# A change to a kernel

A Trainium2 kernel in Tile. Each change is traced through the code before it is run; then its result is given, and at the end why.

## The inputs

From the reference program:

~~~python
D_MODEL = 1024
BATCH = 1
SEQ = 1024
DEPTH = 1
SSM_EXPAND = 2
SSM_D_INNER = SSM_EXPAND * D_MODEL
SSM_HEAD_DIM = 64
SSM_HEADS = SSM_D_INNER // SSM_HEAD_DIM
SSM_GROUPS = 4
SSM_HEADS_PER_GROUP = SSM_HEADS // SSM_GROUPS
SSM_D_STATE = 128
SSM_CONV = 4
SSM_CHUNK = 128
SSM_BC_DIM = SSM_GROUPS * SSM_D_STATE
SSM_CONV_DIM = SSM_D_INNER + 2 * SSM_BC_DIM
SSM_NORM_GROUP = SSM_D_INNER // SSM_GROUPS
SSM_DT_MIN = 0.001
SSM_DT_MAX = 0.1
LRU_WIDTH = 1280
LRU_BLOCKS = 10
LRU_BLOCK = LRU_WIDTH // LRU_BLOCKS
LRU_CONV = 4
LRU_C = 8.0
FFN_HIDDEN = -(-8 * D_MODEL // (3 * 256)) * 256
RMS_EPS = 1e-6
N_GATES = 2 * D_MODEL
IN_PROJ_DIM = N_GATES + SSM_D_INNER + SSM_CONV_DIM + SSM_HEADS + 2 * LRU_WIDTH
IN_SPLITS = (
    N_GATES,
    N_GATES + SSM_D_INNER,
    N_GATES + SSM_D_INNER + SSM_CONV_DIM,
    N_GATES + SSM_D_INNER + SSM_CONV_DIM + SSM_HEADS,
    N_GATES + SSM_D_INNER + SSM_CONV_DIM + SSM_HEADS + LRU_WIDTH,
)
~~~

The reference program's inputs, by name, type and shape:

~~~text
x: float32 [1, 1024, 1024]
norm1_w: float32 [1, 1024]
w_in: float32 [1, 1024, 9760]
b_branch_gate: float32 [1, 2048]
ssm_conv_w: float32 [1, 4, 3072]
ssm_conv_b: float32 [1, 3072]
ssm_dt_bias: float32 [1, 32]
ssm_a_log: float32 [1, 32]
ssm_d: float32 [1, 32]
ssm_norm_w: float32 [1, 2048]
w_out_ssm: float32 [1, 2048, 1024]
lru_conv_w: float32 [1, 4, 1280]
lru_conv_b: float32 [1, 1280]
lru_w_r: float32 [1, 10, 128, 128]
lru_b_r: float32 [1, 1280]
lru_w_i: float32 [1, 10, 128, 128]
lru_b_i: float32 [1, 1280]
lru_lambda: float32 [1, 1280]
w_out_lru: float32 [1, 1280, 1024]
w_out: float32 [1, 1024, 1024]
norm2_w: float32 [1, 1024]
w_ffn_in: float32 [1, 1024, 5632]
w_ffn_out: float32 [1, 2816, 1024]
norm_f_w: float32 [1024]
~~~

## The kernel

This version passes the check below. Parts that the changes do not touch are left out, as marked.

~~~python
from contextlib import ExitStack
import concourse.bass as bass
import concourse.tile as tile
from concourse import mybir
from concourse.masks import make_identity
from concourse._compat import with_exitstack
F32 = mybir.dt.float32
F32R = mybir.dt.float32r
AF = mybir.ActivationFunctionType
ALU = mybir.AluOpType
PSUM = bass.MemoryType.PSUM
DRAM = bass.MemoryType.DRAM
P = 128
D = 1024
T = 1024
H = T // 2
KD = D // P
# ... lines 18 to 21 left out
NCH = T // P
DIN = 2048
NLRU = 10
LRUW = NLRU * P
FF = 2816
NFF = FF // P
# ... lines 28 to 34 left out
C_LX = 7200
C_LG = 8480
PJ_GATE = 0
PJ_Z = 16
PJ_X = 32
PJ_B = 48
PJ_C = 52
PJ_LX = 56
PJ_LG = 66
PARAM_SIZES = dict(
    n1=8, gb=16, cw=24 * 4, cb=24, dsk=16, snw=16, lcw=10 * 4, lcb=10, lbr=10, lbi=10, lam=10, n2=8, nf=8,
)
PARAM_OFF = {}
_o = 0
for _k, _n in PARAM_SIZES.items():
    PARAM_OFF[_k] = _o
    _o += _n
# ... lines 52 to 58 stand in the diff
    nc = tc.nc
    V, S, G, PE = nc.vector, nc.scalar, nc.gpsimd, nc.tensor
    const = ctx.enter_context(tc.tile_pool(name="const", bufs=1))
    wpool = ctx.enter_context(tc.tile_pool(name="wpool", bufs=2, reuse_waits="tile"))
    dram = ctx.enter_context(tc.tile_pool(name="dram", bufs=1, space=DRAM))
    def load(dst, src):
        nc.sync.dma_start(out=dst, in_=src)
    def store(dst, src):
        nc.sync.dma_start(out=dst, in_=src)
    pinned = {}
    def pin(ins):
        e = ins.ins.engine
        if e in pinned:
            tc.add_manual_dep(
                ins.ins,
                pinned[e],
                mybir.DependencyInfo(mybir.DependencyClass.NoSync, mybir.DependencyReason.DATA),
                reason="order",
            )
        pinned[e] = ins.ins.name
    def split(hi, lo, src):
        S.copy(hi, src)
        V.tensor_tensor(lo, src, hi.bitcast(F32), op=ALU.subtract)
    def split_scaled(hi, lo, src, col):
# ... lines 83 to 89 stand in the diff
    def x_tiles(g, b):
        return [PJ_X + g * 4 + b * 2 + j for j in range(2)]
# ... lines 92 to 121 stand in the diff
            return
        src, kt = wseq[i]
        raw = wpool.tile([P, kt, P], F32, name="raw", tag="raw", bufs=2)
        hi = wpool.tile([P, kt, P], F32R, name="whi", tag="whi")
        lo = wpool.tile([P, kt, P], F32R, name="wlo", tag="wlo")
        n = kt // parts
        for k in range(0, kt, n):
            load(raw[:, k : k + n], src[:, k : k + n])
            split(hi[:, k : k + n], lo[:, k : k + n], raw[:, k : k + n])
        wready.append((hi, lo))
    def next_w(n=1):
        i = wnext[0]
        wnext[0] = i + 1
        while len(wready) < min(i + 1 + n, wstop[0]):
            prefetch_w()
        w = wready[i]
        wready[i] = None
        return w
    def mm3(ps, wts, xs, ks=None):
        n = len(xs)
        for i in ks if ks is not None else range(n):
            wh, wl = wts(i)
            xh, xl = xs[i]
            PE.matmul(ps, wh, xh, start=i == 0, stop=False)
            PE.matmul(ps, wl, xh, start=False, stop=False)
            PE.matmul(ps, wh, xl, start=False, stop=i == n - 1)
    def rms_scale(dst, sq, ps, scale, eps):
        ps = ps[:, : sq.shape[-1]]
        PE.matmul(ps, ones, sq, start=True, stop=True)
        S.activation(dst, ps, AF.Sqrt, bias=eps, scale=scale)
        V.reciprocal(dst, dst)
    def rms_scale_soon(dst, parts, ps, scale, eps):
        nb = dst.shape[-1] // P
        for b in range(nb):
            for i, sq in enumerate(parts):
                PE.matmul(
# ... lines 158 to 171 left out
    hcol = [slice(0, H), slice(H, T)]
    def unit(pool, dt_=F32R, name="un"):
        return pool.tile([P, 2, H], dt_, name=name, tag="un")
    def act_pair(pool, src):
        u = unit(pool)
        hi, lo = u[:, 0, :], u[:, 1, :]
        split(hi, lo, src)
        return hi, lo
    def temp(name="tm", dt_=F32):
        return tp.tile([P, H], dt_, name=name, tag="tm")
    def load_half(src, name="ld"):
        t_ = temp(name)
        load(t_, src)
        return t_
# ... lines 186 to 188 left out
    def pcol(name, i=0):
        o = PARAM_OFF[name] + i
        return par[:, o : o + 1]
# ... lines 192 to 197 left out
    epst = const.tile([P, 2], F32, name="epst")
    V.memset(epst[:, 0:1], EPS)
    V.memset(epst[:, 1:2], 4.0 * EPS)
    tri = const.tile([P, P], F32, name="tri")
    G.memset(tri, 1.0)
    G.affine_select(out=tri, in_=tri, pattern=[[1, P]], compare_op=ALU.is_ge, fill=0.0, base=0, channel_multiplier=-1)
    ustr = const.tile([P, P], F32, name="ustr")
    G.memset(ustr, 1.0)
    G.affine_select(out=ustr, in_=ustr, pattern=[[-1, P]], compare_op=ALU.is_gt, fill=0.0, base=0, channel_multiplier=1)
    with tc.tile_pool(name="warm", bufs=1, space=PSUM) as wp_:
        wps = wp_.tile([P, P], F32, name="wps")
        for _ in range(WARM):
            PE.matmul(wps, ones, ones, start=True, stop=True)
    half = const.tile([P, 16 + 96 + 24 + 20], F32, name="half")
    hgb = half[:, 0:16]
    hcw = half[:, 16:112]
    hcb = half[:, 112:136]
    hbr = half[:, 136:146]
    hbi = half[:, 146:156]
    for d_, n_ in ((hgb, "gb"), (hcw, "cw"), (hcb, "cb"), (hbr, "lbr"), (hbi, "lbi")):
        V.tensor_scalar_mul(d_, psl(n_), 0.5)
    hb = const.tile([P, 2, NH], F32, name="hb")
    anat = const.tile([P, NH], F32, name="anat")
    lsp = const.tile([P, NLRU], F32, name="lsp")
    cc = const.tile([P, NLRU], F32, name="cc")
    ncc = const.tile([P, NLRU], F32, name="ncc")
    cs_d = dram.tile([2, P, P], F32, name="cs_d")
    ecs_d = dram.tile([2, P, P], F32, name="ecs_d")
# ... lines 226 to 243 stand in the diff
            return pp.tile([P, T], F32, name="pj", tag="pj")
        st_dt = ExitStack()
        dtf = st_dt.enter_context(tc.tile_pool(name="dtp", bufs=1, reuse_waits="tile")).tile([P, T], F32, name="dtf")
        with tc.tile_pool(name="n1p", bufs=1, reuse_waits="tile") as n1p:
            xr = [[n1p.tile([P, H], F32, name=f"xr{h}{k}") for k in range(KD)] for h in range(2)]
            xw = [
                [
                    (n1p.tile([P, H], F32R, name=f"xh{h}{k}"), n1p.tile([P, H], F32R, name=f"xl{h}{k}"))
                    for k in range(KD)
                ]
                for h in range(2)
            ]
            rs1 = [n1p.tile([P, H], F32, name=f"rs1{h}") for h in range(2)]
            for h in range(2):
                for k in range(KD):
                    load(xr[h][k], xT[k, :, hcol[h]])
                    if (h, k) == (0, 3):
                        prefetch_w(2)
            ws = [next_w(0) for _ in range(2)]
            def parts(h, k):
                x, (hi, lo) = xr[h][k], xw[h][k]
                if k % 2:
                    V.tensor_scalar_mul(hi, x, pcol("n1", k))
                else:
                    S.activation(hi, x, AF.Copy, scale=pcol("n1", k))
                V.scalar_tensor_tensor(lo, x, pcol("n1", k), hi.bitcast(F32), op0=ALU.mult, op1=ALU.subtract)
                if k == 0:
                    S.activation(rs1[h], x, AF.Square)
                else:
                    sq = n1p.tile([P, H], F32, name="sq1", bufs=3)
                    S.activation(sq, x, AF.Square)
                    G.tensor_tensor(rs1[h], rs1[h], sq, op=ALU.add)
            def raw_gate(ps, w, h):
                mm3(ps[:, hcol[h]], lambda k: (w[0][:, k, :], w[1][:, k, :]), xw[h])
            def raw_gate_out(i, ps, h):
                gt = n1p.tile([P, H], F32, name="sq1", bufs=3)
                V.tensor_tensor(gt, ps[:, hcol[h]], rs1[h], op=ALU.mult)
                S.activation(gt, gt, AF.Tanh, bias=hgb[:, i : i + 1], scale=0.5)
                store(gate_d[i][:, hcol[h]], gt)
            def normalise(h, ks):
                for k in ks:
                    V.scalar_tensor_tensor(xr[h][k], xr[h][k], pcol("n1", k), rs1[h], op0=ALU.mult, op1=ALU.mult)
                    S.copy(hn[h][k][0], xr[h][k])
# ... lines 287 to 292 stand in the diff
                pss = [proj_tile(), proj_tile(), sp1.tile([P, T], F32, name="pj2", bufs=1)]
                for h in range(2):
                    for k in range(KD):
                        parts(h, k)
                    raw_gate(pss[0], ws[0], h)
                    if h == 1:
                        prefetch_w()
                        scale(0)
                        normalise(0, range(0, 4))
                    raw_gate(pss[1], ws[1], h)
                scale(1)
                for i in range(2):
                    for h in range(2):
                        raw_gate_out(i, pss[i], h)
                normalise(0, range(4, 8))
                w = next_w()
# ... lines 309 to 319 left out
            for i in range(1, 4):
                V.tensor_tensor(stack, stack, ident[:, i * NH : (i + 1) * NH], op=ALU.add)
            wdt = n1p.tile([P, KD, NH], F32, name="wdt")
            load(wdt, w_dt)
            ps = proj_tile()
            for h in range(2):
                for k in range(KD):
                    r = slice(k % 4 * NH, (k % 4 + 1) * NH)
                    PE.matmul(ps[r, hcol[h]], wdt[:, k, :], xr[h][k], start=k < 4, stop=k >= 4)
                S.copy(dtf[:, hcol[h]], ps[:, hcol[h]])
        def project(done):
            wh, wl = next_w()
            ps = proj_tile()
            for h in range(2):
                for q in range(2):
                    mm3(
                        ps[:, hcol[h]],
                        lambda k: (wh[:, k, :], wl[:, k, :]),
                        hn[h],
                        range(q * 4, q * 4 + 4),
                    )
                    if h == 1 and q == 1:
                        done(ps)
                    yield
        def project_now(done):
            for _ in project(done):
                pass
        load(hb, heads.rearrange("a h -> (a h)").partition_broadcast(P).rearrange("p (a h) -> p a h", a=2))
        flat = lambda t_: t_.rearrange("p c h -> p (c h)")
        with tc.tile_pool(name="spp", bufs=1, reuse_waits="tile") as spp, tc.tile_pool(
# ... lines 350 to 405 left out
        def conv(dst, ps, taps, bias):
            S.activation(dst, ps, AF.Identity, bias=bias, scale=taps[3])
            for s in (1, 2, 3):
                pin(
                    V.scalar_tensor_tensor(
                        dst[:, s:], ps[:, : T - s], taps[3 - s], dst[:, s:], op0=ALU.mult, op1=ALU.add
                    )
                )
        with ExitStack() as ssm:
            sp = ssm.enter_context(tc.tile_pool(name="ssm", bufs=2, reuse_waits="tile"))
            sps = ssm.enter_context(tc.tile_pool(name="sps", bufs=1, space=PSUM))
            def conv_silu(dst, ps, ch):
                conv(dst, ps, [hcw[:, ch * 4 + j : ch * 4 + j + 1] for j in range(4)], hcb[:, ch : ch + 1])
                th = sp.tile([P, T], F32, name="th", bufs=1)
                S.activation(th, dst, AF.Tanh)
                V.scalar_tensor_tensor(dst, th, 1.0, dst, op0=ALU.add, op1=ALU.mult)
            xs, zs, bc = {}, {}, {}
            def x_done(f):
                i = f - PJ_X
                k = (i // 4, i % 4 // 2)
                def done(ps):
                    if i % 2 == 0:
                        xs[k] = sp.tile([P, 2, T], F32, name="xs", bufs=4)
                    conv_silu(xs[k][:, i % 2, :], ps, i)
                return done
            def z_done(f):
                i = f - PJ_Z
                def done(ps):
                    z = zs[i] = sp.tile([P, T], F32, name="zs", bufs=3)
                    S.activation(z, ps, AF.Tanh, scale=0.5)
                    V.scalar_tensor_tensor(z, z, 1.0, ps, op0=ALU.add, op1=ALU.mult)
                return done
            def gate_done(f):
                i = f - PJ_GATE
                def done(ps):
                    gt = sp.tile([P, T], F32, name="gt", bufs=1)
                    S.activation(gt, ps, AF.Tanh, bias=hgb[:, i : i + 1], scale=0.5)
                    store(gate_d[i], gt)
                return done
            def b_done(f):
                g = f - PJ_B
                def done(ps):
                    Bf = sp.tile([P, T], F32, name="Bf", bufs=1)
                    conv_silu(Bf, ps, 16 + g)
                    bc[g] = [Bf, None]
# ... lines 451 to 459 left out
            def c_done(f):
                g = f - PJ_C
                def done(ps):
                    Bf = bc[g][0]
                    Cf = sp.tile([P, T], F32, name="Cf")
                    conv_silu(Cf, ps, 20 + g)
                    CBm = sp.tile([P, NCH, P], F32, name="CBm")
                    for q in range(2):
                        cps = sps.tile([P, 4, P], F32, name="tr")
                        for c in range(4):
                            cs_ = slice((q * 4 + c) * P, (q * 4 + c + 1) * P)
                            PE.matmul(cps[:, c, :], Bf[:, cs_], Cf[:, cs_], start=True, stop=True)
                        V.tensor_tensor(
                            CBm[:, q * 4 : q * 4 + 4, :], cps, tri.unsqueeze(1).to_broadcast([P, 4, P]), op=ALU.mult
                        )
                    bc[g] += [Cf, CBm]
# ... lines 476 to 526 left out
            def chunk(g, b, c, St, xdt, xdd, E, ecsb):
                cs_ = slice(c * P, (c + 1) * P)
                x = xs[g, b]
                _, Bt, Cf, _ = bc[g]
# ... lines 531 to 562 left out
                if c > 0:
                    t1 = sp.tile([P, 2, P], F32, name="t1")
# ... lines 565 to 597 left out
            for f in [PJ_B, PJ_C] + x_tiles(0, 0):
                for _ in fill_of(f):
                    pass
            transpose_b(0)
            steps = [(g, b, c) for g in range(NG) for b in range(2) for c in range(NCH)]
            fill, side = iter(()), iter(())
            got = [fetch(*steps[0]), fetch(*steps[1])]
            St = nxt = None
            for i, (g, b, c) in enumerate(steps):
                if c == 0:
                    for _ in fill:
                        pass
                    fs = fills[g, b]
                    fill, nf, done = fill_all(fs), 4 * len(fs), 0
                    if (g, b) == (NG - 1, 1):
                        nf -= 4 * late
                    if i == 0:
                        while done < early:
                            next(fill)
                            done += 1
                        nxt = ahead(*steps[0], got[0][0])
                St = chunk(g, b, c, St, *nxt, got.pop(0)[1])
                if (b, c) == (1, NCH - 1) and g < NG - 1:
                    transpose_b(g + 1)
                if i + 1 < len(steps):
                    nxt = ahead(*steps[i + 1], got[0][0])
                if i + 2 < len(steps):
                    got.append(fetch(*steps[i + 2]))
                while done < (c + 1) * nf // NCH:
                    next(side, None)
                    next(fill)
                    done += 1
                if c == NCH - 1:
                    for _ in side:
                        pass
                    side = gate_and_norm(g, b)
            for _ in fill:
                next(side, None)
# ... lines 636 to 710 stand in the diff
        if first:
            S.activation(acc, src, AF.Square)
        else:
# ... lines 714 to 724 stand in the diff
                ps = bank()
                mm_act(ps, w, yn[h])
                r = res[d][:, h, :]
                if q == 0:
                    S.copy(r, ps)
                else:
# ... lines 731 to 737 stand in the diff
        for h in range(2):
            ps = bank()
            mm3(ps, lambda k: (w[k // 5][0][:, k % 5, :], w[k // 5][1][:, k % 5, :]), yl[h])
            r = res[d][:, h, :]
# ... lines 742 to 904 stand in the diff
        load(res[:, d, :], res_d[d])
    for gi in range(len(FFG) - 1):
        act = acts[gi]
        for d in range(KD):
            w = next_w()
            for h in range(2):
                ps = bank()
                mm_act(ps, w, act[h])
                r = res[:, d, hcol[h]]
                V.tensor_tensor(r, r, ps, op=ALU.add)
            if d == 1 and gi + 1 < len(FFG) - 1:
                acts[gi + 1] = load_group(gi + 1)
# ... lines 917 to 923 stand in the diff
    def w_last(d):
        def wts(k):
            b = d * nk + k
# ... lines 927 to 933 stand in the diff
            rs = acc
            rms_scale(rs, acc, bank(), 1.0 / D, epst[:, 0:1])
        else:
            rs = bank()[:, : t1 - t0]
            rms_scale_soon(rs, [acc, sq], rs, 1.0 / D, epst[:, 0:1])
        for d0, d1 in ((0, 2), (2, 4), (4, 6), (6, 8)):
            for d in range(d0, d1):
                yield
                V.tensor_tensor(res[:, d, c], res[:, d, c], rs, op=ALU.mult)
            store(out[d0:d1, :, c].rearrange("d p t -> p d t"), res[:, d0:d1, c])
    ended = iter(())
    for t0, t1 in ((0, 512), (512, 768), (768, 1024)):
        n = t1 - t0
        h, c = t0 // H, slice(t0 % H, t0 % H + n)
        acc = temp("acc")[:, :n]
        for d in range(KD):
            ps = bank()[:, :n]
            mm3(ps, w_last(d), [(a[:, c], b[:, c]) for a, b in act[h]])
            r = res[:, d, t0:t1]
            V.tensor_tensor(r, r, ps, op=ALU.add)
            if d == 0:
                S.activation(acc, r, AF.Square)
            else:
                sq = temp("sq2")[:, :n]
                S.activation(sq, r, AF.Square)
                if d < KD - 1 or t1 < T:
                    V.tensor_tensor(acc, acc, sq, op=ALU.add)
            S.activation(r, r, AF.Copy, scale=pcol("nf", d))
            if d > 0:
                next(ended, None)
        for _ in ended:
            pass
        ended = finish(t0, t1, acc, sq)
    for _ in ended:
        pass
# ... lines 969 to 974 left out
def _layout(i):
    import numpy as np
    a = {k: np.asarray(v) for k, v in i.items()}
    w_in = a["w_in"][0]
# ... lines 979 to 988 left out
    par = dict(
# ... lines 990 to 995 left out
        lcw=taps(a["lru_conv_w"][0]),
        lcb=_cols(a["lru_conv_b"][0]),
# ... lines 998 to 1000 left out
        n2=_cols(a["norm2_w"][0]),
# ... lines 1002 to 1007 left out
    return dict(
        xT=a["x"][0].T.reshape(KD, P, T),
        w_in=_tiles(w_in, cols),
# ... lines 1011 to 1013 left out
        w_o=_tiles(a["w_out"][0], dcols),
        w_fi=_tiles(a["w_ffn_in"][0], [P * j for j in range(2 * NFF)]),
        w_fo=wfo,
        w_fl=wfo[:, :, FFG[-1][0] :].transpose(0, 2, 1, 3).reshape(-1, 4, P, P).transpose(0, 2, 1, 3).reshape(-1, P, 4 * P),
        lru_w=np.stack([a["lru_w_r"][0], a["lru_w_i"][0]]).transpose(2, 1, 0, 3),
# ... lines 1019 to 1040 left out
~~~

## The check

Each version is built for the chip and then run in the instruction-level simulator with its race detector on. The run must end, and the outputs must be finite and agree with the reference within bounds. A version can fail by a data race, a semaphore race, a deadlock, NaN or inf, wrong values, a read of memory that it has not written, or a refusal by the build. The simulator fills memory that was never written with NaN and refuses most reads of bytes that still belong to an earlier tile. Tile gives a tile its slot at its first write; tiles of one tag take their slots in the order in which the code first writes them, while other ready work may be reordered; a deadlock over slots is found when the kernel is built.

## Change 1, to the kernel above

~~~diff
--- before.py
+++ after.py
@@ -52,7 +52,7 @@
 NPARAM = _o
 WARM = 12
 NTMP = 13
-NUNIT = 29
+NUNIT = 30
 FFG = ((0, 6), (6, 12), (12, 17), (17, 22))
 @with_exitstack
 def hybrid_block(ctx, tc, xT, w_in, w_dt, w_os, w_ol, w_o, w_fi, w_fo, w_fl, lru_w, params, heads, out):
@@ -83,7 +83,7 @@
         S.activation(hi, src, AF.Copy, scale=col)
         V.scalar_tensor_tensor(lo, src, col, hi.bitcast(F32), op0=ALU.mult, op1=ALU.subtract)
     raw_gates = 4
-    last_gates = 2
+    direct_gates = 2
     early = 6
     late = 2
     order = [PJ_GATE + i for i in range(raw_gates)]
@@ -92,30 +92,33 @@
     def z_tiles(g, b):
         return [PJ_Z + g * 4 + b * 2 + j for j in range(2)]
     fills = {}
-    gate_next = raw_gates
     order += [PJ_B, PJ_C] + x_tiles(0, 0)
     for g in range(NG):
-        n = 2 if g < 2 else 1
-        fills[g, 0] = x_tiles(g, 1) + z_tiles(g, 0) + [PJ_GATE + gate_next + i for i in range(n)]
-        gate_next += n
+        fills[g, 0] = x_tiles(g, 1) + z_tiles(g, 0)
         if g < NG - 1:
             fills[g, 1] = [PJ_B + g + 1, PJ_C + g + 1] + x_tiles(g + 1, 0) + z_tiles(g, 1)
         else:
-            fills[g, 1] = z_tiles(g, 1) + [PJ_GATE + i for i in range(gate_next, 16 - last_gates)]
+            fills[g, 1] = z_tiles(g, 1) + [PJ_GATE + raw_gates + i for i in range(direct_gates)]
         order += fills[g, 0] + fills[g, 1]
-    for j in range(NLRU):
-        order += [PJ_LX + j, PJ_LG + j]
-    order += [PJ_GATE + i for i in range(16 - last_gates, 16)]
+    order += [PJ_LX, PJ_LG]
+    gpairs = [(PJ_GATE + i, PJ_GATE + i + 1) for i in range(raw_gates + direct_gates, 16, 2)]
+    ppairs = []
+    for j in range(1, NLRU):
+        ppairs.append((PJ_LX + j, PJ_LG + j))
+        if j % 2 == 0:
+            ppairs.append(gpairs.pop(0))
+    ppairs += gpairs
     wseq = [(w_in[f], KD) for f in order]
+    wstop = [len(wseq)]
     wseq += [(w_os[d, q], 8) for q in range(2) for d in range(KD)]
     wseq += [(w_ol[d, :, 5 * q : 5 * q + 5], 5) for d in range(KD) for q in range(2)]
-    wseq += [(w_o[d], KD) for h in range(2) for d in range(KD)]
+    wo_order = [list(range(KD)), [4, 5, 6, 7, 0, 1, 2, 3]]
+    wseq += [(w_o[d], KD) for h in range(2) for d in wo_order[h]]
     wseq_out = len(wseq)
     for k0, k1 in FFG[:-1]:
         wseq += [(w_fo[d, :, k0:k1], k1 - k0) for d in range(KD)]
     wready = []
     wnext = [0]
-    wstop = [wseq_out]
     def prefetch_w(parts=1):
         i = len(wready)
         if i == wstop[0]:
@@ -226,18 +229,24 @@
     gate_d = [dram.tile([P, T], F32, name=f"gate_d{i}") for i in range(16)]
     yn_d = [dram.tile([P, T], F32, name=f"yn_d{i}") for i in range(16)]
     yl_d = [dram.tile([P, T], F32, name=f"yl_d{i}") for i in range(NLRU)]
+    hn_d = [dram.tile([P, T], F32, name=f"hn_d{k}") for k in range(KD)]
     res_d = [dram.tile([P, T], F32, name=f"res_d{i}") for i in range(KD)]
     act_d = [dram.tile([P, T], F32, name=f"act_d{i}") for i in range(NFF)]
-    with ExitStack() as st1:
+    st_hn, st1, st_pp = ExitStack(), ExitStack(), ExitStack()
+    if True:
+        hnp = st_hn.enter_context(tc.tile_pool(name="hnp", bufs=1, reuse_waits="tile", side="right"))
         cst = st1.enter_context(tc.tile_pool(name="cst", bufs=1, reuse_waits="tile", side="right"))
+        hnq = st1.enter_context(tc.tile_pool(name="hnq", bufs=1, reuse_waits="tile", side="right"))
         dt = cst.tile([P, NCH, NH], F32, name="dt")
         cs = cst.tile([P, NCH, NH], F32, name="cs")
         dec = cst.tile([P, NCH, NH], F32, name="dec")
         etot = cst.tile([P, NCH, NH], F32, name="etot")
-        hnp = st1.enter_context(tc.tile_pool(name="hnp", bufs=1, reuse_waits="tile", side="right"))
-        pp = st1.enter_context(tc.tile_pool(name="pp", bufs=2, space=PSUM))
+        pp = st_pp.enter_context(tc.tile_pool(name="pp", bufs=2, space=PSUM))
         hn = [
-            [(hnp.tile([P, H], F32R, name=f"hnh{h}{k}"), hnp.tile([P, H], F32R, name=f"hnl{h}{k}")) for k in range(KD)]
+            [
+                tuple((hnq if h == 1 and k < 4 else hnp).tile([P, H], F32R, name=f"hn{x}{h}{k}") for x in "hl")
+                for k in range(KD)
+            ]
             for h in range(2)
         ]
         def proj_tile():
@@ -287,6 +296,7 @@
                     (V if k % 2 else G).tensor_tensor(
                         hn[h][k][1], xr[h][k], hn[h][k][0].bitcast(F32), op=ALU.subtract
                     )
+                    store(hn_d[k][:, hcol[h]], xr[h][k])
             def scale(h):
                 rms_scale_soon(rs1[h], [rs1[h]], sp1.tile([P, H], F32, name="nps"), 1.0 / D, epst[:, 0:1])
             with tc.tile_pool(name="sps1", bufs=2, space=PSUM) as sp1:
@@ -636,75 +646,209 @@
                 next(side, None)
             for _ in side:
                 pass
-        tp = ctx.enter_context(tc.tile_pool(name="tp", bufs=NTMP, reuse_waits="tile"))
-        ar0 = ctx.enter_context(tc.tile_pool(name="ar0", bufs=8, reuse_waits="tile"))
-        with tc.tile_pool(name="lru", bufs=1, reuse_waits="tile", side="right") as lp, tc.tile_pool(
-            name="lps", bufs=2, space=PSUM
-        ) as lps:
-            u_, gl_ = {}, {}
-            def lx_done(j):
-                def done(ps):
-                    u = lp.tile([P, T], F32, name="u", bufs=2)
-                    conv(u, ps, [pcol("lcw", j * 4 + i) for i in range(4)], pcol("lcb", j))
-                    uh = lp.tile([P, T], F32R, name="uh")
-                    ul = lp.tile([P, T], F32R, name="ul")
-                    split(uh, ul, u)
-                    u_[j] = u, uh, ul
-                return done
-            def lg_done(j):
-                def done(ps):
-                    gl = lp.tile([P, T], F32, name="gl")
-                    S.activation(gl, ps, AF.Gelu_apprx_tanh)
-                    gl_[j] = gl
-                return done
-            def lru_gates(j):
-                u, uh, ul = u_.pop(j)
-                raw = lp.tile([P, 2, P], F32, name="lraw", bufs=2)
-                load(raw, lru_w[:, j])
-                gw = lp.tile([P, 2, P], F32R, name="lwh", bufs=2)
-                gl = lp.tile([P, 2, P], F32R, name="lwl", bufs=2)
-                split(gw, gl, raw)
-                th = []
-                for q, bname in ((0, hbr), (1, hbi)):
-                    gp = lps.tile([P, T], F32, name="gp", tag="gp")
-                    for c in hcol:
-                        mm3(gp[:, c], lambda k: (gw[:, q, :], gl[:, q, :]), [(uh[:, c], ul[:, c])])
-                    t_ = lp.tile([P, T], F32, name=f"lth{q}", bufs=2 - q)
-                    S.activation(t_, gp, AF.Tanh, bias=bname[:, j : j + 1], scale=0.5)
-                    th.append(t_)
-                a = lp.tile([P, T], F32, name="a", bufs=2)
-                S.activation(a, th[0], AF.Exp, bias=cc[:, j : j + 1], scale=cc[:, j : j + 1])
-                S.activation(th[0], th[0], AF.Tanh, bias=ncc[:, j : j + 1], scale=ncc[:, j : j + 1])
-                a2 = lp.tile([P, T], F32, name="a2")
-                S.activation(a2, a, AF.Square)
-                V.scalar_tensor_tensor(th[0], a2, 1.0, th[0], op0=ALU.add, op1=ALU.mult)
-                S.activation(th[0], th[0], AF.Sqrt)
-                V.scalar_tensor_tensor(u, th[1], 1.0, u, op0=ALU.add, op1=ALU.mult)
-                V.scalar_tensor_tensor(u, u, 0.5, th[0], op0=ALU.mult, op1=ALU.mult)
-                V.tensor_tensor_scan(a, a, u, 0.0, op0=ALU.mult, op1=ALU.add)
-                V.tensor_tensor(a, a, gl_.pop(j), op=ALU.mult)
-                store(yl_d[j], a)
-            for j in range(NLRU):
-                project_now(lx_done(j))
-                project_now(lg_done(j))
-                lru_gates(j)
-            def gate_done(i):
-                def done(ps):
-                    gt = lp.tile([P, T], F32, name="gl")
-                    S.activation(gt, ps, AF.Tanh, bias=hgb[:, i : i + 1], scale=0.5)
-                    store(gate_d[i], gt)
-                return done
-            y0 = [act_pair(ar0, load_half(yn_d[i][:, hcol[0]])) for i in range(8)]
-            for i in range(16 - last_gates, 16):
-                project_now(gate_done(i))
+    st1.close()
+    st_ar = ExitStack()
+    ar = st_ar.enter_context(tc.tile_pool(name="ar", bufs=NUNIT, reuse_waits="tile"))
+    sp1 = st_ar.enter_context(tc.tile_pool(name="sp1", bufs=5, reuse_waits="tile"))
+    blk = lambda t_: t_.rearrange("p (k c) -> p k c", c=P)
+    row = lambda t_: t_.rearrange("p a b -> p (a b)")
+    raws, wops = {}, {}
+    def pair_load(n, srcs):
+        raws[n] = []
+        for src in srcs:
+            raw = wpool.tile([P, KD, P], F32, name="raw", tag="raw", bufs=2)
+            load(raw, src)
+            raws[n].append(raw)
+    def pair_a1(n):
+        hi = wpool.tile([P, KD, P], F32R, name="whi", tag="whi")
+        lo = wpool.tile([P, KD, P], F32R, name="wlo", tag="wlo")
+        split(hi, lo, raws[n][0])
+        wops[n] = {"a11": (hi[:, 0:4, :], lo[:, 0:4, :]), "a12": (hi[:, 4:8, :], lo[:, 4:8, :])}
+    def pair_sums(n):
+        g_, u_ = raws[n]
+        s1 = sp1.tile([P, H], F32, name="ws1", tag="ws1")
+        wops[n]["raw1"] = s1
+        G.tensor_tensor(blk(s1), u_[:, 0:4, :], u_[:, 4:8, :], op=ALU.add)
+        G.tensor_tensor(u_[:, 0:4, :], u_[:, 0:4, :], g_[:, 0:4, :], op=ALU.add)
+        G.tensor_tensor(g_[:, 0:4, :], g_[:, 0:4, :], blk(s1), op=ALU.add)
+        G.tensor_tensor(g_[:, 4:8, :], g_[:, 4:8, :], g_[:, 0:4, :], op=ALU.add)
+    def pair_s1(n):
+        hi, lo = (sp1.tile([P, H], F32R, name=x, tag="ws1") for x in ("ws1h", "ws1l"))
+        split(hi, lo, wops[n].pop("raw1"))
+        wops[n]["s1"] = blk(hi), blk(lo)
+    def pair_s(n, q):
+        hi, lo = unit(ar, name="wsh"), unit(ar, name="wsl")
+        split(row(hi), row(lo), raws[n][q].rearrange("p k c -> p (k c)"))
+        for i, name in enumerate((("s2", "s4"), ("s3", "a22"))[q]):
+            wops[n][name] = blk(hi[:, i, :]), blk(lo[:, i, :])
+    def product(ps, w, xs, first, last):
+        for k in range(4):
+            wh, wl = w[0][:, k, :], w[1][:, k, :]
+            xh, xl = xs[k]
+            PE.matmul(ps, wh, xh, start=first and k == 0, stop=False, skip_group_check=True)
+            PE.matmul(ps, wl, xh, start=False, stop=False, skip_group_check=True)
+            PE.matmul(ps, wh, xl, start=False, stop=last and k == 3, skip_group_check=True)
+    def t_parts(x, k, u1, u2):
+        V.tensor_tensor(u1[:, 0, :], u1[:, 0, :], u1[:, 1, :], op=ALU.subtract)
+        V.tensor_tensor(u1[:, 1, :], u1[:, 1, :], u2[:, 1, :], op=ALU.subtract)
+        V.tensor_tensor(u2[:, 1, :], u2[:, 1, :], u1[:, 0, :], op=ALU.add)
+        V.tensor_tensor(u2[:, 0, :], u2[:, 0, :], u2[:, 1, :], op=ALU.subtract)
+        for u, names in ((u1, ("t1", "t3")), (u2, ("t4", "t2"))):
+            hi, lo = unit(ar, name="xth"), unit(ar, name="xtl")
+            split(row(hi), row(lo), row(u))
+            for i, name in enumerate(names):
+                x[name][k] = hi[:, i, :], lo[:, i, :]
+    def pair(n, x, c11, pump, nxt=None, first=False):
+        wo = wops.pop(n)
+        raws.pop(n)
+        c0, c1 = unit(ar, F32, "c0"), unit(ar, F32, "c1")
+        prep = (lambda f, *a: f(nxt, *a)) if nxt is not None else (lambda f, *a: None)
+        px, pv = bank(), bank()
+        product(px, wo["a11"], x["b11"], True, False)
+        S.copy(c1[:, 0, :], px)
+        pump()
+        if first:
+            product(px, wo["a12"], x["b21"], False, True)
+            product(pv, wo["s1"], x["t1"], True, False)
+        else:
+            product(pv, wo["s1"], x["t1"], True, False)
+            pump()
+            product(px, wo["a12"], x["b21"], False, True)
+        prep(pair_a1)
+        prep(pair_sums)
+        py = bank()
+        product(py, wo["s2"], x["t2"], True, False)
+        c11(c0, px)
+        V.tensor_tensor(c0[:, 1, :], c1[:, 0, :], py, op=ALU.subtract)
+        pump()
+        product(py, wo["s3"], x["t3"], False, True)
+        prep(pair_s1)
+        V.tensor_tensor(c1[:, 0, :], py, c1[:, 0, :], op=ALU.subtract)
+        V.tensor_tensor(c1[:, 1, :], c1[:, 0, :], pv, op=ALU.subtract)
+        pump()
+        pz = bank()
+        product(pz, wo["a22"], x["t4"], True, True)
+        V.tensor_tensor(c1[:, 0, :], pz, c1[:, 0, :], op=ALU.add)
+        prep(pair_s, 1)
+        pump()
+        product(pv, wo["s4"], x["b22"], False, True)
+        V.tensor_tensor(c0[:, 1, :], c0[:, 1, :], pv, op=ALU.add)
+        prep(pair_s, 0)
+        pump()
+        return c0, c1
+    def lru(j, gl, c0=None, u=None):
+        if u is None:
+            u = unit(ar, F32, "u")
+            conv(row(u), row(c0), [pcol("lcw", j * 4 + i) for i in range(4)], pcol("lcb", j))
+            S.activation(row(gl), row(gl), AF.Gelu_apprx_tanh)
+        yield
+        uh, ul = unit(ar, name="uh"), unit(ar, name="ul")
+        split(row(uh), row(ul), row(u))
+        raw = sp1.tile([P, H], F32, name="lraw", tag="ws1")
+        load(raw[:, : 2 * P], lru_w[:, j].rearrange("p a c -> p (a c)"))
+        gw = sp1.tile([P, H], F32R, name="lw", tag="ws1")
+        split(gw[:, : 2 * P], gw[:, 2 * P :], raw[:, : 2 * P])
+        yield
+        th = []
+        for q, bname in ((0, hbr), (1, hbi)):
+            wh, wl = (gw[:, (2 * i + q) * P : (2 * i + q + 1) * P] for i in range(2))
+            t_ = unit(ar, F32, f"lth{q}")
+            for h in range(2):
+                gp = bank()
+                mm3(gp, lambda k: (wh, wl), [(uh[:, h, :], ul[:, h, :])])
+                S.activation(t_[:, h, :], gp, AF.Tanh, bias=bname[:, j : j + 1], scale=0.5)
+            th.append(t_)
+            yield
+        t0, t1, uf = (row(t_) for t_ in (*th, u))
+        a = row(unit(ar, F32, "a"))
+        a2 = row(unit(ar, F32, "a2"))
+        S.activation(a, t0, AF.Exp, bias=cc[:, j : j + 1], scale=cc[:, j : j + 1])
+        S.activation(t0, t0, AF.Tanh, bias=ncc[:, j : j + 1], scale=ncc[:, j : j + 1])
+        S.activation(a2, a, AF.Square)
+        V.scalar_tensor_tensor(uf, t1, 1.0, uf, op0=ALU.add, op1=ALU.mult)
+        yield
+        V.scalar_tensor_tensor(t0, a2, 1.0, t0, op0=ALU.add, op1=ALU.mult)
+        S.activation(t0, t0, AF.Sqrt)
+        yield
+        V.scalar_tensor_tensor(uf, uf, 0.5, t0, op0=ALU.mult, op1=ALU.mult)
+        V.tensor_tensor_scan(a, a, uf, 0.0, op0=ALU.mult, op1=ALU.add)
+        G.tensor_tensor(a, a, row(gl), op=ALU.mult)
+        store(yl_d[j], a)
+        yield
+    x1 = {
+        "b11": [hn[0][k] for k in range(4)],
+        "b21": [hn[0][4 + k] for k in range(4)],
+        "b22": [hn[1][4 + k] for k in range(4)],
+        **{t: [None] * 4 for t in ("t1", "t2", "t3", "t4")},
+    }
+    bs = {}
+    def hn_load(k):
+        for i in (k, k + 4):
+            bs[i] = unit(ar, F32, "b")
+            load(row(bs[i]), hn_d[i])
+    u0, gl0 = unit(ar, F32, "u"), unit(ar, F32, "c1")
+    def lx0_done(ps):
+        conv(row(u0), ps, [pcol("lcw", i) for i in range(4)], pcol("lcb", 0))
+    def lg0_done(ps):
+        S.activation(row(gl0), ps, AF.Gelu_apprx_tanh)
+    hn_load(0)
+    hn_load(1)
+    pieces = [project(lx0_done), project(lg0_done)]
+    for k in range(4):
+        t_parts(x1, k, bs.pop(k), bs.pop(k + 4))
+        if k < 2:
+            hn_load(k + 2)
+        if k == 3:
+            pair_load(0, [w_in[f] for f in ppairs[0]])
+        for _ in range(2):
+            next(pieces[k // 2], None)
+    for q in pieces:
+        for _ in q:
+            pass
+    pair_a1(0)
+    pair_sums(0)
+    pair_s1(0)
+    pair_s(0, 0)
+    pair_s(0, 1)
+    st_pp.close()
     pb = ctx.enter_context(tc.tile_pool(name="pb", bufs=8, space=PSUM, reuse_waits="tile"))
-    st_ar = ExitStack()
-    ar1 = st_ar.enter_context(tc.tile_pool(name="ar1", bufs=NUNIT, reuse_waits="tile"))
-    keep = ctx.enter_context(tc.tile_pool(name="keep", bufs=1, reuse_waits="tile", side="right"))
     def bank():
         return pb.tile([P, H], F32, name="pbk", tag="pbk")
-    def load_acts(pool, srcs, h):
-        return [act_pair(pool, load_half(s[:, hcol[h]])) for s in srcs]
+    sides = [lru(0, gl0, u=u0)]
+    def pump():
+        if sides:
+            try:
+                next(sides[0])
+            except StopIteration:
+                sides.pop(0)
+                pump()
+    def gate_c11(i):
+        def c11(c0, px):
+            S.activation(c0[:, 0, :], px, AF.Tanh, bias=hgb[:, i : i + 1], scale=0.5)
+        return c11
+    def copy_c11(c0, px):
+        S.copy(c0[:, 0, :], px)
+    for n, (f0, f1) in enumerate(ppairs):
+        nxt = n + 1 if n + 1 < len(ppairs) else None
+        if nxt:
+            pair_load(nxt, [w_in[f] for f in ppairs[nxt]])
+        if f0 >= PJ_LX:
+            c0, c1 = pair(n, x1, copy_c11, pump, nxt)
+            sides.append(lru(f0 - PJ_LX, c1, c0))
+        else:
+            c0, c1 = pair(n, x1, gate_c11(f0), pump, nxt)
+            S.activation(c0[:, 1, :], c0[:, 1, :], AF.Tanh, bias=hgb[:, f0 : f0 + 1], scale=0.5)
+            S.activation(row(c1), row(c1), AF.Tanh, bias=hgb[:, f1 : f1 + 1], scale=0.5)
+            store(gate_d[f0], row(c0))
+            store(gate_d[f1], row(c1))
+    while sides:
+        pump()
+    st_hn.close()
+    st_br = ExitStack()
+    br = st_br.enter_context(tc.tile_pool(name="br", bufs=5, reuse_waits="tile", side="right"))
+    tp = st_ar.enter_context(tc.tile_pool(name="tp", bufs=NTMP, reuse_waits="tile"))
+    def load_acts(srcs, h, pool=None):
+        return [act_pair(pool or ar, load_half(s[:, hcol[h]])) for s in srcs]
     def mm_act(ps, w, xs):
         mm3(ps, lambda k: (w[0][:, k, :], w[1][:, k, :]), xs)
     def sumsq(acc, src, first):
@@ -714,11 +858,13 @@
             sq = temp("sq2")[:, : src.shape[-1]]
             S.activation(sq, src, AF.Square)
             G.tensor_tensor(acc, acc, sq, op=ALU.add)
-    res = [unit(ar1, F32, "res") for d in range(KD)]
+    wstop[0] = wseq_out
+    prefetch_w()
+    yn = [load_acts(yn_d[:8], h) for h in range(2)]
+    res = [unit(br if d < 5 else ar, F32, "res") for d in range(KD)]
     for q in range(2):
-        yn = [
-            y0 if q == 0 and h == 0 else load_acts(ar0 if h == 0 else ar1, yn_d[q * 8 : q * 8 + 8], h) for h in range(2)
-        ]
+        if q == 1:
+            yn = [load_acts(yn_d[8:], h) for h in range(2)]
         for d in range(KD):
             w = next_w()
             for h in range(2):
@@ -731,7 +877,7 @@
                     V.tensor_tensor(r, r, ps, op=ALU.add)
                     gt = load_half(gate_d[d][:, hcol[h]], "gt")
                     V.scalar_tensor_tensor(r, gt, 1.0, r, op0=ALU.add, op1=ALU.mult)
-    yl = [load_acts(ar1, yl_d, h) for h in range(2)]
+    yl = [load_acts(yl_d, h) for h in range(2)]
     mg = [[None] * KD for _ in range(2)]
     for d in range(KD):
         w = next_w(), next_w()
@@ -742,163 +888,80 @@
             gt = load_half(gate_d[8 + d][:, hcol[h]], "gt")
             V.scalar_tensor_tensor(gt, gt, 1.0, ps, op0=ALU.add, op1=ALU.mult)
             V.tensor_tensor(r, r, gt, op=ALU.add)
-        mg[0][d] = act_pair(ar0, res[d][:, 0, :])
+        mg[0][d] = act_pair(ar, res[d][:, 0, :])
     for d in range(KD):
-        mg[1][d] = act_pair(ar1, res[d][:, 1, :])
-    raws, wops = {}, {}
-    def pair_load(j):
-        raws[j] = []
-        for q in range(2):
-            raw = wpool.tile([P, KD, P], F32, name="raw", tag="raw", bufs=2)
-            load(raw, w_fi[q * NFF + j])
-            raws[j].append(raw)
-    def pair_a1(j):
-        raw = raws[j][0]
-        hi = wpool.tile([P, KD, P], F32R, name="whi", tag="whi")
-        lo = wpool.tile([P, KD, P], F32R, name="wlo", tag="wlo")
-        split(hi, lo, raw)
-        wops[j] = {"a11": (hi[:, 0:4, :], lo[:, 0:4, :]), "a12": (hi[:, 4:8, :], lo[:, 4:8, :])}
-    blk = lambda t_: t_.rearrange("p (k c) -> p k c", c=P)
-    def pair_sums(j):
-        g_, u_ = raws[j]
-        s12, s34 = unit(ar1, F32, "s12"), unit(ar1, F32, "s34")
-        s = [blk(t_[:, i, :]) for t_ in (s12, s34) for i in range(2)]
-        G.tensor_tensor(s[0], u_[:, 0:4, :], u_[:, 4:8, :], op=ALU.add)
-        G.tensor_tensor(s[1], s[0], g_[:, 0:4, :], op=ALU.add)
-        G.tensor_tensor(s[2], g_[:, 0:4, :], u_[:, 0:4, :], op=ALU.add)
-        G.tensor_tensor(s[3], s[1], g_[:, 4:8, :], op=ALU.add)
-        wops[j]["s"] = s12, s34
-    def pair_a22(j):
-        u = unit(ar1, name="a22")
-        hi, lo = blk(u[:, 0, :]), blk(u[:, 1, :])
-        split(hi, lo, raws[j][1][:, 4:8, :])
-        wops[j]["a22"] = hi, lo
-    def pair_s(j, i):
-        src = wops[j]["s"][i]
-        hi, lo = unit(ar1, name="sh"), unit(ar1, name="sl")
-        split(hi, lo, src)
-        for q in range(2):
-            wops[j][f"s{2 * i + q + 1}"] = blk(hi[:, q, :]), blk(lo[:, q, :])
-    xop = {}
-    def xop_put(name, k, pool, src, neg=False):
-        if k % 2 == 0:
-            xop.setdefault(name, []).append((unit(pool, name="xh"), unit(pool, name="xl")))
-        hi, lo = (t_[:, k % 2, :] for t_ in xop[name][k // 2])
-        if neg:
-            S.activation(hi, src, AF.Copy, scale=-1.0)
-            V.scalar_tensor_tensor(lo, src, -1.0, hi.bitcast(F32), op0=ALU.mult, op1=ALU.subtract)
-        else:
-            split(hi, lo, src)
-    def product(ps, w, x, first, last):
-        for k in range(4):
-            wh, wl = w[0][:, k, :], w[1][:, k, :]
-            xh, xl = (t_[:, k % 2, :] for t_ in xop[x][k // 2])
-            PE.matmul(ps, wh, xh, start=first and k == 0, stop=False, skip_group_check=True)
-            PE.matmul(ps, wl, xh, start=False, stop=False, skip_group_check=True)
-            PE.matmul(ps, wh, xl, start=False, stop=last and k == 3, skip_group_check=True)
-    rs2 = [keep.tile([P, H], F32, name=f"rs2{h}") for h in range(2)]
-    bn = {}
+        mg[1][d] = act_pair(ar, res[d][:, 1, :])
+    rs2u = unit(ar, F32, "rs2")
+    rs2 = [rs2u[:, h, :] for h in range(2)]
+    x2 = {t: [None] * 4 for t in ("b11", "b21", "b22", "t1", "t2", "t3", "t4")}
+    bn = [None] * KD
+    fpair = lambda j: [w_fi[q * NFF + j] for q in range(2)]
     for h in range(2):
-        for d in range(KD):
+        for i, d in enumerate(wo_order[h]):
             w = next_w()
-            if h == 1 and d == KD - 1:
-                pair_load(0)
-                pair_a1(0)
+            if h == 1 and i == KD - 2:
+                pair_load(0, fpair(0))
             ps = bank()
             mm_act(ps, w, mg[h])
+            if h == 1 and i == KD - 1:
+                pair_a1(0)
+                pair_sums(0)
+                pair_s1(0)
             r = temp("r")
             load(r, xT[d, :, hcol[h]])
             V.scalar_tensor_tensor(r, ps, 0.5, r, op0=ALU.mult, op1=ALU.add)
             store(res_d[d][:, hcol[h]], r)
-            sumsq(rs2[h], r, d == 0)
-            k, kh = d % 4, d // 4
-            if k % 2 == 0:
-                bn[h, kh, k // 2] = unit(ar1, F32, "bn")
-            b = lambda h_, kh_: bn[h_, kh_, k // 2][:, k % 2, :]
-            S.activation(b(h, kh), r, AF.Copy, scale=pcol("n2", d))
+            sumsq(rs2[h], r, i == 0)
             if h == 0:
-                xop_put(("b11", "b21")[kh], k, ar1, b(h, kh))
-            elif kh == 0:
-                V.tensor_tensor(b(0, 0), b(1, 0), b(0, 0), op=ALU.subtract)
-                xop_put("t1", k, ar1, b(0, 0))
+                bn[d] = unit(br if d < 5 else ar, F32, "bn")
+            b = bn[d][:, h, :]
+            S.activation(b, r, AF.Copy, scale=pcol("n2", d))
+            k = d % 4
+            if h == 0:
+                x2[("b11", "b21")[d // 4]][k] = act_pair(ar, b)
+            elif d >= 4:
+                x2["b22"][k] = act_pair(ar, b)
             else:
-                pool = ar0 if k < 2 else ar1
-                V.tensor_tensor(b(0, 0), b(1, 1), b(0, 0), op=ALU.subtract)
-                xop_put("t2", k, pool, b(0, 0))
-                G.tensor_tensor(b(1, 0), b(1, 0), b(1, 1), op=ALU.subtract)
-                V.tensor_tensor(b(0, 1), b(0, 1), b(0, 0), op=ALU.subtract)
-                xop_put("t3", k, pool, b(1, 0))
-                xop_put("t4", k, pool, b(0, 1))
-                xop_put("n22", k, pool, b(1, 1), neg=True)
-            if h == 1 and d == 0:
+                t_parts(x2, k, bn[k], bn[k + 4])
+            if h == 1 and i == 0:
                 rms_scale(rs2[0], rs2[0], bank(), 1.0 / D, epst[:, 0:1])
-    pair_sums(0)
     pair_s(0, 0)
-    pair_a22(0)
     pair_s(0, 1)
+    def ffn_c11(c0, px):
+        V.tensor_tensor(c0[:, 0, :], px, rs2[0], op=ALU.mult)
+    rs_done = [False]
+    def ffn_pump():
+        if not rs_done[0]:
+            rs_done[0] = True
+            rms_scale(rs2[1], rs2[1], bank(), 1.0 / D, epst[:, 0:1])
     for j in range(NFF):
-        wo = wops[j]
-        last = j == NFF - 1
-        nxt = lambda f, *a: None if last else f(j + 1, *a)
-        nxt(pair_load)
-        px, pv, py, pz = bank(), bank(), None, None
-        product(px, wo["a11"], "b11", True, False)
-        s1 = temp("s1")
-        S.copy(s1, px)
-        if j == 0:
-            product(px, wo["a12"], "b21", False, True)
-            product(pv, wo["s1"], "t1", True, False)
-        else:
-            product(pv, wo["s1"], "t1", True, False)
-            product(px, wo["a12"], "b21", False, True)
-        nxt(pair_a1)
-        nxt(pair_sums)
-        py = bank()
-        product(py, wo["s2"], "t2", True, False)
-        if j == 0:
-            rms_scale(rs2[1], rs2[1], bank(), 1.0 / D, epst[:, 0:1])
-        sg = temp("sg")
-        V.tensor_tensor(sg, px, rs2[0], op=ALU.mult)
-        S.activation(sg, sg, AF.Silu)
-        u2 = temp("u2")
-        V.tensor_tensor(u2, s1, py, op=ALU.subtract)
-        product(py, wo["s3"], "t3", False, True)
-        nxt(pair_s, 0)
-        V.tensor_tensor(s1, py, s1, op=ALU.subtract)
-        su = temp("su")
-        V.tensor_tensor(su, pv, s1, op=ALU.add)
-        pz = bank()
-        product(pz, wo["a22"], "t4", True, True)
-        nxt(pair_a22)
-        V.tensor_tensor(s1, pz, s1, op=ALU.add)
-        V.tensor_tensor(s1, s1, rs2[0], op=ALU.mult)
-        V.tensor_tensor(sg, sg, s1, op=ALU.mult)
-        store(act_d[j][:, hcol[0]], sg)
-        product(pv, wo["s4"], "n22", False, True)
-        nxt(pair_s, 1)
-        V.tensor_tensor(u2, u2, pv, op=ALU.subtract)
-        V.tensor_tensor(u2, u2, rs2[1], op=ALU.mult)
-        S.activation(u2, u2, AF.Silu)
-        V.tensor_tensor(su, su, rs2[1], op=ALU.mult)
-        V.tensor_tensor(u2, u2, su, op=ALU.mult)
-        store(act_d[j][:, hcol[1]], u2)
-        del wops[j], raws[j]
+        nxt = j + 1 if j + 1 < NFF else None
+        if nxt:
+            pair_load(nxt, fpair(nxt))
+        c0, c1 = pair(j, x2, ffn_c11, ffn_pump, nxt, j == 0)
+        V.tensor_tensor(c0[:, 1, :], c0[:, 1, :], rs2[1], op=ALU.mult)
+        S.activation(row(c0), row(c0), AF.Silu)
+        V.tensor_tensor(row(c1), row(c1), row(rs2u), op=ALU.mult)
+        V.tensor_tensor(row(c0), row(c0), row(c1), op=ALU.mult)
+        store(act_d[j], row(c0))
+    st_br.close()
     st_ar.close()
+    tp = ctx.enter_context(tc.tile_pool(name="tp", bufs=NTMP, reuse_waits="tile"))
     hp = ctx.enter_context(tc.tile_pool(name="hp", bufs=1, reuse_waits="tile"))
-    ar2 = ctx.enter_context(tc.tile_pool(name="ar2", bufs=NUNIT - 8, reuse_waits="tile"))
+    ar = ctx.enter_context(tc.tile_pool(name="ar", bufs=NUNIT, reuse_waits="tile"))
     res = hp.tile([P, KD, T], F32, name="res2")
     wstop[0] = len(wseq)
     prefetch_w()
     wl = []
     nl = FFG[-1][1] - FFG[-1][0]
-    def last_w(n, pool):
+    def last_w(n):
         for i in range(len(wl), n):
             raw = wpool.tile([P, H], F32, name="raw", tag="raw", bufs=2)
             load(raw, w_fl[i])
-            wl.append(act_pair(pool, raw))
+            wl.append(act_pair(ar, raw))
     def load_group(gi):
         k0, k1 = FFG[gi]
-        return [load_acts(ar0 if gi == len(FFG) - 1 and h else ar2, act_d[k0:k1], h) for h in range(2)]
+        return [load_acts(act_d[k0:k1], h) for h in range(2)]
     acts = [None] * len(FFG)
     acts[0] = load_group(0)
     for d in range(KD):
@@ -917,7 +980,7 @@
             if gi == len(FFG) - 2 and d >= 1:
                 if d == 1:
                     acts[gi + 1] = load_group(gi + 1)
-                last_w(d, ar2)
+                last_w(d)
         acts[gi] = None
     nk = nl
     act = acts[-1]
@@ -927,7 +990,7 @@
             c = slice(b % 4 * P, (b % 4 + 1) * P)
             return wl[b // 4][0][:, c], wl[b // 4][1][:, c]
         return wts
-    last_w(KD * nk // 4, ar2)
+    last_w(KD * nk // 4)
     def finish(t0, t1, acc, sq):
         c = slice(t0, t1)
         if t1 < T:
~~~

### Trace

1. The diff, hunk by hunk.
- Constants: `NUNIT` goes from 29 to 30.
- Order: gates 6 to 15 and LRU blocks 1 to 9 leave `order` for `ppairs`. `wstop` starts at the end of `order`, and `wo_order` permutes the second `w_o` pass.
- Pools: `hn` is split between `hnp` (24 tiles) and `hnq` (`h == 1 and k < 4`, 8 tile pairs counted hi and lo). `st1`, `st_hn` and `st_pp` are separate stacks, and `hn_d` is a new DRAM copy.
- LRU block: replaced by `ar` (30 slots, tag `un`), `sp1` (5 slots, tag `ws1`), a shared seven-product `pair`, generator `lru`, and `pump`.
- Merge: `yn`, `yl` and `mg` move from `ar0`/`ar1` to `ar`; `res` is divided between `br` (5 slots) and `ar`; `tp` is opened in `st_ar`.
- FFN: `x2` replaces `xop`, and its loop calls `pair`. `ar` and `tp` are reopened for the tail.

2. Schedule counts. Gates are 4 raw, 2 direct (4 and 5) and 5 pairs `range(6, 16, 2)`, which gives 16. Inside `ppairs`, j = 1..9 gives nine LRU pairs, with a gate pair after j = 2, 4, 6 and 8 and one left at the end, 14 in all. `fills[3, 1]` has 4 tiles, so `nf` = 16 − 4·2 = 8. That covers the two z tiles, and the remaining drain covers gates 4 and 5. The counts close.

3. Is the algebra right? Let g = (A11, A12), u = (a21, a22). `pair_sums` gives s1 = a21+a22, u lower = s3 = a21+A11, g lower = s2 = A11+s1, g upper = s4 = A12+s2. `pair_a1` reads raw g before this overwrite. `t_parts` leaves t1 = b11−b12, t3 = b12−b22, t2 = b22+t1, t4 = b21−t2.
C12 = P1 − s2·t2 + s1·t1 + s4·b22. Expanding the b11 terms: A11 − s2 + s1 = 0. For b12: s2 − s1 = A11. For b22: −s2 + s4 = A12. This is correct.
`c1[:, 0, :]` is s2·t2 + s3·t3 − P1 + a22·t4. Its b11 coefficient is s2 − A11 − a22 = a21, and its b21 coefficient is a22. For b12 it is −s2 + s3 + a22 = 0, and for b22 s2 − s3 − a22 = 0. This is correct. `c1[:, 1, :]` subtracts `pv` while that holds only s1·t1, because the s4 product comes later. Its b12 coefficient becomes −s2 + s3 + s1 = a21. The values close.

4. PSUM use in `pair`: `px`, `pv`, `py`, `pz` each take a whole 2 KiB bank. The second product on a bank starts with `start=False`, and each bank has one group, so no group clears another's written-bits. The reads of partial `py` and `pv` are in program order with the next product. The Trainium skill's PSUM page allows a synchronised read in the middle of a group. Pool instructions in `pair_sums` and `lru` touch only SBUF, so the ban on PSUM for that engine is kept.

5. Tag `ws1`, 5 slots. Weights hold `ws1h`, `ws1l`, and before them `raw1`; the active `lru` holds `lraw` and `gw`. `pump` advances only `sides[0]`, so one LRU is active. The greatest live set is raw1, ws1h, ws1l and gw with a possible lraw, which is 5. This closes.

6. Tag `un` in the projection phase. The four t operands take 4 units per k, 16 in all; b11, b21 and b22 sit in `hnp`. Pair weights take 4 (`wsh`, `wsl` twice), `c0` and `c1` take 2, and the active `lru` at most 6 (gl, u, uh, ul, th0, th1, or gl, u, t0, t1, a, a2). That is 28. At the second pair, lru0's last step (a, u, t0, gl) meets lru1's pending c0, c1: 16+4+1+2+4 = 27. All fit in 30.

7. Is `hnq` still readable in `project(lx0_done)`? `st1.close()` precedes it, and `project` runs `mm3` over `hn[h]` for both halves, so `hn[1][0:4]` in `hnq` is read after its pool closed. The new `sp1` and the top of `ar` plausibly lie over those bytes. Releases depend on all accessors, and a new tile that waits on such a release would still be ordered; whether the builder refuses or accepts a read after the close is not shown. This stays an open risk, not a certain failure.

8. Tag `un` in the merge. `yn` takes 16 plus 3 `res` = 19. `yl` takes 20 plus 3 `res`, with `mg[0]` growing: at d = 6 that is 20+3+7 = 30. At d = 7 the last matmuls on `yl` precede `mg[0][7]`. It fits exactly.

9. Tag `un` while `x2` is built. At h = 1, i = 4 the live units are `mg[1]` 8, `rs2u` 1, `bn` 5, 6, 7 in `ar` 3, b11 and b21 8, b22 4, t of k = 0 4, which is 28. At k = 1 four more are wanted, 32 in all. Is that already a cycle? The matmuls of i = 6 and 7 read `mg[1]`, weights and banks and do not depend on the waiting t units, so ready work may run ahead and free 8 slots. This one closes.

10. Tag `un` once `x2` is complete. `act_pair(ar, b)` takes one unit per k for b11, b21 and b22: 12. `t_parts` runs `unit(ar, name="xth"), unit(ar, name="xtl")` twice per k: 16. `rs2u` is one more, 29. All 28 operand units are read by every `pair(j, x2, ...)` up to j = 21, and `rs2u` is read there too, so none is released before the last FFN pair. `mg` and `bn` are gone by then.

One slot of 30 remains. `pair_s(0, 0)` asks for `wsh` and `wsl`: `wsh` takes slot 30 and `wsl` has none. `wsh` is released only after the s2 and s4 products, which also read `wsl`. The other 29 are released only after pair 21, which follows pair 0. If another of the outstanding units takes slot 30 first, the shortage remains: pair 0 needs 4 weight units plus `c0` and `c1`, so 29+6 = 35.

11. Could other slots help? `br` has 5, and 30+5 is 35, but only `res` and `bn` with d < 5 are drawn from `br`; `t_parts`, `act_pair`, `pair_s` and `pair` all name `ar`. The rebinding of `ar` comes after `st_ar.close()`, past the FFN loop. The removed code had 29 slots in `ar1` plus 8 in `ar0`, 37 in all. Reordering cannot free a slot here, because every holder waits on pairs that need the missing unit. The cycle stands.

12. Space in the FFN phase: `ar` 120 KiB, `sp1` 10, `tp` 26, `br` 20, `wpool` 24, constants about 5, roughly 205 of 208 KiB. Some constant lines are left out, so an exact byte sum cannot be formed. Nothing printed exceeds the limit.

13. Weighing. The arithmetic, PSUM groups and the earlier phases' slots close. The read of `hnq` after its pool closed is possible trouble whose effect the printed lines do not settle. The shortage in `ar` is certain on every schedule: 29 units are pinned through the FFN loop and six more are required from 30 slots. The forecast is a deadlock over slots of tag `un`, found when the kernel is built, with `pair_s(0, 0)` waiting for its second unit.

Verdict before the run: it deadlocks (chance of passing: 4 in 100).

### Result

The version deadlocked.

~~~text
DeadlockException: Deadlock detected!
Tile raw_11263 (needed by I-11264, InstDMACopy from kernel.py::65) is waiting for a slot of tag 'raw' (without tag= or offset=, a tile's tag is its name) of pool 'wpool' (bufs=2); all of that tag's slots are held by raw_11148, raw_11150.
Tile wsl_11256 (needed by I-11258, InstTensorTensor from kernel.py::81) is waiting for a slot of tag 'un' of pool 'ar' (bufs=30); all of that tag's slots are held by rs2_10527, un_10566, un_10609, un_10652, un_10695, un_10738, un_10781, un_10824, un_10867, un_10907, un_10953, un_10995, un_11037, wsh_11255, xth_11083, xth_11087, xth_11134, xth_11138, xth_11189, xth_11193, xth_11247, xth_11251, xtl_11084, xtl_11088, xtl_11135, xtl_11139, xtl_11190, xtl_11194, xtl_11248, xtl_11252.
If the tiles on a line above must be live at the same time, raise bufs= for their tag or give some of them another tag.
  line 1100, in kernel: nc = build(arrays)
  line 1093, in build: with tile.TileContext(nc) as tc:
~~~

## Trying a fix

Step 10 found it: wsl_11256, for I-11258, lacks a slot beside rs2_10527, twelve un, eight xth, eight xtl and wsh_11255 in 30. Five pinned units must move to idle br, since ar cannot grow: rs2u and four t units, with one bn going to ar.

~~~diff
--- before.py
+++ after.py
@@ -689,11 +689,11 @@
             PE.matmul(ps, wl, xh, start=False, stop=False, skip_group_check=True)
             PE.matmul(ps, wh, xl, start=False, stop=last and k == 3, skip_group_check=True)
-    def t_parts(x, k, u1, u2):
+    def t_parts(x, k, u1, u2, pool2=None):
         V.tensor_tensor(u1[:, 0, :], u1[:, 0, :], u1[:, 1, :], op=ALU.subtract)
         V.tensor_tensor(u1[:, 1, :], u1[:, 1, :], u2[:, 1, :], op=ALU.subtract)
         V.tensor_tensor(u2[:, 1, :], u2[:, 1, :], u1[:, 0, :], op=ALU.add)
         V.tensor_tensor(u2[:, 0, :], u2[:, 0, :], u2[:, 1, :], op=ALU.subtract)
-        for u, names in ((u1, ("t1", "t3")), (u2, ("t4", "t2"))):
-            hi, lo = unit(ar, name="xth"), unit(ar, name="xtl")
+        for u, names, pool in ((u1, ("t1", "t3"), ar), (u2, ("t4", "t2"), pool2 or ar)):
+            hi, lo = unit(pool, name="xth"), unit(pool, name="xtl")
             split(row(hi), row(lo), row(u))
             for i, name in enumerate(names):
@@ -892,5 +892,5 @@
     for d in range(KD):
         mg[1][d] = act_pair(ar, res[d][:, 1, :])
-    rs2u = unit(ar, F32, "rs2")
+    rs2u = unit(br, F32, "rs2")
     rs2 = [rs2u[:, h, :] for h in range(2)]
     x2 = {t: [None] * 4 for t in ("b11", "b21", "b22", "t1", "t2", "t3", "t4")}
@@ -914,5 +914,5 @@
             sumsq(rs2[h], r, i == 0)
             if h == 0:
-                bn[d] = unit(br if d < 5 else ar, F32, "bn")
+                bn[d] = unit(br if d < 4 else ar, F32, "bn")
             b = bn[d][:, h, :]
             S.activation(b, r, AF.Copy, scale=pcol("n2", d))
@@ -923,5 +923,5 @@
                 x2["b22"][k] = act_pair(ar, b)
             else:
-                t_parts(x2, k, bn[k], bn[k + 4])
+                t_parts(x2, k, bn[k], bn[k + 4], br if k % 2 else ar)
             if h == 1 and i == 0:
                 rms_scale(rs2[0], rs2[0], bank(), 1.0 / D, epst[:, 0:1])
~~~

In ar 24 pinned units, four weight units, c0 and c1 make exactly 30. In br, rs2u keeps one slot; at k = 1 the two units take those of bn[0] and bn[1], at k = 3 those of bn[2] and bn[3], each freed by the earlier split. No pool grows. While x2 is built, ar still waits for mg[1] at k = 2, which later matmuls release. The open risk is the read of hnq after its close; passing is somewhat likelier than not. Chance of passing: 66 in 100.

The patched version passed the check.

The run confirms that build and simulation now pass, in the simulator and not on a chip; it does not test the hunks singly. The patch cures the fault and keeps the whole change, but leaves `ar` no spare slot in the FFN loop. "Five pinned units must move" is too strong: the five could also be taken from among `c0`, `c1` and the four weight units. The forecast's risk in `hnq` did not show.

## Why change 1 failed

Slots in another pool help only tiles drawn from that pool, so the units live together are counted pool by pool, operands pinned through a loop included. Before the change, `pool = ar0 if k < 2 else ar1` put 8 of the 28 operand units in `ar0`. With 20 operands and 7 weight units, `ar1` needed 27 of its 29 slots; the products' results came from `temp` and `rs2` from `keep`.

On a chip. The build stops while the instructions are being ordered, so no program exists and nothing reaches a chip.

The trace in hindsight. The real cause was reached; steps 10 and 11 decided it.

Step 1 is false in "8 tile pairs counted hi and lo": `hnq` gets 4 pairs, 8 tiles.

The build got past `x2`, which supports step 9's closing. Step 7's doubt about `hnq` is settled for the check: the patched version leaves those lines as they were and passed.

To carry over. When a change merges pools that shared a tag's load, count the units that must be live together at the peak of each phase, including operands pinned through a whole loop, against the one pool's `bufs`.
